# A change to a kernel

A Trainium2 kernel in Tile. Each change is traced through the code before it is run; then its result is given, and at the end why.

## The inputs

From the reference program:

~~~python
D_MODEL = 2048
BATCH = 1
SEQ = 256
DEPTH = 1
SSM_WIDTH = D_MODEL // 2
SSM_GROUP = 16
SSM_GROUPS = SSM_WIDTH // SSM_GROUP
SSM_STATE = 64
DT_MIN = 0.001
DT_MAX = 0.1
ATTN_HEADS = 8
HEAD_DIM = 128
ATTN_WIDTH = ATTN_HEADS * HEAD_DIM
MOBA_BLOCK = 256
MOBA_TOPK = 3
Q_BLOCK = 128
REL_BUCKETS = 32
REL_MAX_DIST = 128
D_FF = 4 * D_MODEL
N_MOD = 6
EPS = 1e-6
NEG_INF = -1e30
IN_WIDTH = SSM_WIDTH + 3 * ATTN_WIDTH + 2 * D_MODEL
kernel_name = "hybrid_s5_moba_gated_block"
_drawn_inputs = setup_inputs
def setup_inputs(seed: int = 0) -> dict:
    key = jax.random.key(seed)
    ks = jax.random.split(key, 24)
    f32 = jnp.float32
    nrm = lambda k, shape, s: jax.random.normal(k, shape, f32) * s
    n_idx = jnp.arange(SSM_STATE, dtype=f32)
    a_re = -0.5 + nrm(ks[4], (DEPTH, SSM_GROUPS, SSM_STATE), 0.01)
    a_im = math.pi * n_idx + nrm(ks[5], (DEPTH, SSM_GROUPS, SSM_STATE), 0.01)
    log_dt = jax.random.uniform(ks[6], (DEPTH, SSM_GROUPS), f32,
                                math.log(DT_MIN), math.log(DT_MAX))
    return {
        "x": nrm(ks[0], (BATCH, SEQ, D_MODEL), 1.0),
        "c": nrm(ks[1], (BATCH, D_MODEL), 1.0),
        "rel_bias": nrm(ks[2], (REL_BUCKETS, ATTN_HEADS), 0.5),
        "w_ada": nrm(ks[3], (DEPTH, D_MODEL, N_MOD * D_MODEL), 0.5 * D_MODEL ** -0.5),
        "b_ada": nrm(ks[7], (DEPTH, N_MOD * D_MODEL), 0.02),
        "norm_mix_g": 1.0 + nrm(ks[8], (DEPTH, D_MODEL), 0.02),
        "w_in": nrm(ks[9], (DEPTH, D_MODEL, IN_WIDTH), D_MODEL ** -0.5),
        "ssm_a_re": a_re,
        "ssm_a_im": a_im,
        "ssm_log_dt": log_dt,
        "ssm_b_re": nrm(ks[10], (DEPTH, SSM_GROUPS, SSM_STATE, SSM_GROUP), (2 * SSM_GROUP) ** -0.5),
        "ssm_b_im": nrm(ks[11], (DEPTH, SSM_GROUPS, SSM_STATE, SSM_GROUP), (2 * SSM_GROUP) ** -0.5),
        "ssm_c_re": nrm(ks[12], (DEPTH, SSM_GROUPS, SSM_GROUP, SSM_STATE), (2 * SSM_STATE) ** -0.5),
        "ssm_c_im": nrm(ks[13], (DEPTH, SSM_GROUPS, SSM_GROUP, SSM_STATE), (2 * SSM_STATE) ** -0.5),
        "ssm_d": nrm(ks[14], (DEPTH, SSM_WIDTH), 1.0),
        "w_glu": nrm(ks[15], (DEPTH, SSM_WIDTH, SSM_WIDTH), SSM_WIDTH ** -0.5),
        "b_glu": nrm(ks[16], (DEPTH, SSM_WIDTH), 0.02),
        "w_proj_ssm": nrm(ks[17], (DEPTH, SSM_WIDTH, D_MODEL), SSM_WIDTH ** -0.5),
        "w_proj_attn": nrm(ks[18], (DEPTH, ATTN_WIDTH, D_MODEL), ATTN_WIDTH ** -0.5),
        "w_out": nrm(ks[19], (DEPTH, D_MODEL, D_MODEL), D_MODEL ** -0.5),
        "norm_mlp_g": 1.0 + nrm(ks[20], (DEPTH, D_MODEL), 0.02),
        "w_ff1": nrm(ks[21], (DEPTH, D_MODEL, D_FF), D_MODEL ** -0.5),
        "w_ff2": nrm(ks[22], (DEPTH, D_FF, D_MODEL), D_FF ** -0.5),
        "norm_final_g": 1.0 + nrm(ks[23], (D_MODEL,), 0.02),
    }
def setup_inputs(seed=0):
    import zlib
    import numpy as np
    out = dict(_drawn_inputs(seed))
    spreads = {}
    factors = {'rel_bias': 3.412,
     'norm_mix_g': 8.0,
     'ssm_a_re': 64.0,
     'ssm_a_im': 64.0,
     'ssm_log_dt': 64.0,
     'ssm_b_re': 64.0,
     'ssm_b_im': 64.0,
     'ssm_c_re': 64.0,
     'ssm_c_im': 64.0,
     'w_glu': 2.732,
     'b_glu': 64.0,
     'norm_mlp_g': 6.184,
     'norm_final_g': 8.323}
    for name, (base, spread) in spreads.items():
        noise = np.random.default_rng([zlib.crc32(name.encode()), seed]).standard_normal(out[name].shape)
        drawn = base * np.exp(spread * noise) if base else spread * noise
        out[name] = __import__('jax').numpy.asarray(drawn.astype(out[name].dtype))
    for name, factor in factors.items():
        out[name] = (out[name] * factor).astype(out[name].dtype)
    return out
~~~

## The kernel

This version passes the check below. Parts that the changes do not touch are left out, as marked.

~~~python
import math
from contextlib import ExitStack, nullcontext
import numpy as np
import concourse.bacc as bacc
import concourse.bass as bass
import concourse.tile as tile
from concourse import mybir
from concourse.bass_utils import run_bass_kernel_spmd as _run
from concourse.masks import make_identity
F32 = mybir.dt.float32
F32R = mybir.dt.float32r
I32 = mybir.dt.int32
# ... lines 13 to 15 left out
P = 128
S = 256
D = 2048
KT = D // P
# ... lines 20 to 29 left out
PI2 = float(np.float32(np.round((2 * math.pi - PI1) * 2.0 ** 20) / 2.0 ** 20))
PI3 = 2 * math.pi - PI1 - PI2
SIN2PI = 2.0 * math.pi * (1.0 - 2.0 ** -21)
GELU_A = math.sqrt(0.044715)
GELU_B = math.sqrt(2.0 / math.pi)
VL = 383
# ... lines 36 to 49 stand in the diff
RS2 = .8
SEGS = ((2, 0, 2), (3, 0, 4), (4, 0, 4), (0, 2, 6), (1, 2, 6), (2, 2, 8), (3, 4, 8), (4, 4, 10), (0, 6, 10),
        (1, 6, 12), (2, 8, 12), (3, 8, 14), (4, 10, 16), (3, 14, 16), (0, 10, 16), (1, 12, 16), (2, 12, 16))
XP = ((0, 4), (4, 8), (8, 12), (12, 14), (14, 16))
RAT = 1.5
RSS = .43
# ... lines 56 to 59 left out
NB = 10
# ... lines 61 to 69 left out
class Kern:
    def __init__(self, ctx, tc, a, out):
        self.tc, self.nc, self.a, self.out = tc, tc.nc, a, out
        e = ctx.enter_context
        self.cp = e(tc.tile_pool(name="cp", bufs=1))
        self.big = e(tc.tile_pool(name="big", bufs=1))
        self.wp = e(tc.tile_pool(name="wp", bufs=3))
        self.ps = e(tc.tile_pool(name="ps", bufs=1, space=bass.MemoryType.PSUM))
        self.dr = e(tc.tile_pool(name="dr", bufs=1, space=bass.MemoryType.DRAM))
        self.lanes = {}
        self.early = True
        self.sown = self.seed = None
        self.pool8 = None
        self.last = self.gate = self.hgate = self.agate = None
        self.gates = []
        self.done = []
    def hot(self):
        return self.tc.high_priority(offset=HOT)
    def bank(self, name):
        return self.ps.tile([P, 512], F32, name=name, tag="mm", bufs=5)
    def four(self, name):
        if self.pool8 is None:
            return [self.bank(f"{name}{b}") for b in range(4)]
        self.pool8 = not self.pool8
        n = 1 if self.pool8 else 4
        return [(self.bank if b >= 4 - n else self.aux)(f"{name}{b}") for b in range(4)]
    def aux(self, name):
        return self.ps.tile([P, 512], F32, name=name, tag="ax", bufs=3)
    def tmp(self, name):
        return self.bank(name) if self.early else self.aux(name)
    def slot(self, tag, shape, dt=F32, name=None):
        return self.big.tile(shape, dt, name=name or tag, tag=tag, bufs=1)
    def a2(self, name):
        self.ahl = self.slot("AHL", [P, KT, 2, S], F32R, name=name)
        self.ah, self.al = self.ahl[:, :, 0, :], self.ahl[:, :, 1, :]
    def after(self, ins=None):
        return self.tc.issue_after(ins.ins) if ins else nullcontext()
    def pin(self, ins):
        return self.tc.keep_in_program_order(ins)
# ... lines 109 to 115 stand in the diff
                ln[0].pop(0)()
    def flush(self, *names):
        for n in names or list(self.lanes):
            while self.lanes[n][0]:
                self.lanes[n][0].pop(0)()
    def load(self, src, kt, c0):
        w = self.wp.tile([P, 1024], F32, name="wraw", tag="wraw", bufs=7)
        with self.after(self.last if self.early else None):
            self.last = self.nc.sync.dma_start(w, src[kt * P:(kt + 1) * P, c0:c0 + 1024])
        return w
    def split(self, hi, lo, src):
        with self.after(self.hgate):
            h = self.nc.scalar.copy(hi, src)
        with self.after(self.gate):
            s = self.nc.vector.tensor_sub(lo, src, hi.bitcast(F32))
# ... lines 131 to 137 stand in the diff
                if homes and n in homes:
                    hi, lo = homes[n]()
                else:
                    hi = self.wp.tile([P, 1024], F32R, name="whi", tag="whi", bufs=4)
                    lo = self.wp.tile([P, 1024], F32R, name="wlo", tag="wlo", bufs=4)
                self.gate, self.hgate = self.gates.pop(0) if self.gates else (None, None)
                self.split(hi, lo, w)
                self.gate = self.hgate = None
            yield kt, hi, lo
            self.step()
    def seeded(self, name, seeds):
        if self.sown:
            banks, self.sown = self.sown, None
            return banks
        banks = self.four(name)
        for bank, (old, view) in zip(banks, seeds or ()):
            with self.hot():
                self.seed = self.nc.scalar.copy(view(bank), old)
        return banks
    def tile_t(self, banks, hi, lo, xh, xl, first, last, turn=None, blks=range(8)):
        nc = self.nc
        for blk in blks:
            o = banks[blk // 2][:, (blk % 2) * S:(blk % 2 + 1) * S]
            c = slice(blk * P, (blk + 1) * P)
            with self.after(turn):
                nc.tensor.matmul(o, hi[:, c], xh, start=first and blk % 2 == 0, stop=False, skip_group_check=True)
            nc.tensor.matmul(o, hi[:, c], xl, start=False, stop=False, skip_group_check=True)
            self.mm = nc.tensor.matmul(o, lo[:, c], xh, start=False, stop=last, skip_group_check=True)
    def gemm_t(self, src, kts, c0, xh, xl, koff=0, mid=None, seeds=None, pre=None):
        banks = self.seeded("pt", seeds)
        n = len(kts)
        for i, (kt, hi, lo) in enumerate(self.stream(src, kts, c0)):
            turn = pre(kt) if pre else None
            if mid and i == n // 2:
                mid()
            self.tile_t(banks, hi, lo, xh[:, kt - koff, :], xl[:, kt - koff, :], not seeds and i == 0, i == n - 1, turn)
        return banks
    def gemm_2(self, src, kts, c0s, xh, xl, pre):
        banks = [[self.bank(f"pt{b}") for b in range(4)], [self.aux(f"pu{b}") for b in range(3)]]
        for i, (kt, hi, lo) in enumerate(self.stream(src, kts, c0s)):
            x, y, last = xh[:, kt, :], xl[:, kt, :], i >= 2 * len(kts) - 2
            self.tile_t(banks[i % 2], hi, lo, x, y, i < 2, last, blks=range(6 if i == 1 else 8))
            if i == 0:
                mm = self.mm
            if i == 1:
                pre((mm, self.mm))
                banks[1].append(self.bank("pu3"))
                self.tile_t(banks[1], hi, lo, x, y, True, last, blks=range(6, 8), turn=self.mm)
        return banks
    def stream2(self, src, kts, c0):
        for k0 in kts[::2]:
            with self.tc.high_priority(offset=OFF):
                w = self.wp.tile([P, 1024], F32, name="wraw", tag="wraw", bufs=7)
                self.last = self.nc.sync.dma_start(
                    w.rearrange("p (k n) -> p k n", k=2),
                    src[k0 * P:(k0 + 2) * P, c0:c0 + 512].rearrange("(k p) n -> p k n", p=P))
                hi = self.wp.tile([P, 1024], F32R, name="whi", tag="whi", bufs=4)
                lo = self.wp.tile([P, 1024], F32R, name="wlo", tag="wlo", bufs=4)
                self.gate, self.hgate = self.gates.pop(0) if self.gates else (None, None)
                self.split(hi, lo, w)
                self.gate = self.hgate = None
            yield k0, hi, lo
            self.step()
    def gemm_w(self, src, kts, c0, x2):
        nc = self.nc
        banks = self.four("pw")
        n = len(kts) // 2
        for i, (k0, hi, lo) in enumerate(self.stream2(src, kts, c0)):
            for b in range(4):
                c = [slice(k * 512 + b * P, k * 512 + (b + 1) * P) for k in range(2)]
                for k in range(2):
                    nc.tensor.matmul(banks[b], hi[:, c[k]], x2[:, k0 + k].rearrange("p h s -> p (h s)"),
                                     start=i + k == 0, stop=False, skip_group_check=True)
                for k in range(2):
                    self.mm = nc.tensor.matmul(banks[b][:, 0:S], lo[:, c[k]], x2[:, k0 + k, 0, :], start=False,
                                               stop=i == n - 1 and k == 1, skip_group_check=True)
        return banks
    def homes(self, at, tags):
# ... lines 216 to 226 left out
    def gemm_h(self, src, kts, c0, xh, xl, homes, tail, side=3, turns=((), ())):
        nc = self.nc
        banks = [self.bank(f"pn{b}") for b in range(4)]
        n = len(kts)
        def dot(t, s, i, kt, hi, lo):
            at = [z for j, z in turns[t] if i >= j][-1:]
            o, tk, c = banks[t * 2 + s], slice(t * P, (t + 1) * P), slice(s * 512, (s + 1) * 512)
            with self.after(self.turned[at[0]] if at else last):
                nc.tensor.matmul(o, xh[:, kt, tk], hi[:, c], start=i == 0, stop=False)
            nc.tensor.matmul(o, xl[:, kt, tk], hi[:, c], start=False, stop=False)
            self.mm = nc.tensor.matmul(o, xh[:, kt, tk], lo[:, c], start=False, stop=i == n - 1)
        held, last = [], None
        for i, unit in enumerate(self.stream(src, kts, c0, homes)):
            if i == n - tail - 2:
                self.lanes["ada"][1] = 0.0
            for t in range(2):
                if t and i >= n - tail:
                    held.append((i,) + unit)
                    continue
# ... lines 246 to 256 left out
    def gemm_e(self, src, kts, c0, xh, xl, homes, koff):
        nc = self.nc
        n = len(kts)
        def dot(o, t, c, i, kt, hi, lo, last=None):
            tk, kx = slice(t * P, (t + 1) * P), kt - koff
            with self.after(last):
                nc.tensor.matmul(o, xh[:, kx, tk], hi[:, c], start=i == 0, stop=False)
            nc.tensor.matmul(o, xl[:, kx, tk], hi[:, c], start=False, stop=False)
            self.mm = nc.tensor.matmul(o, xh[:, kx, tk], lo[:, c], start=False, stop=i == n - 1)
        first = [(self.bank("pe0"), slice(0, 512)), (self.aux("pe1"), slice(512, 1024))]
        held = []
        for i, unit in enumerate(self.stream(src, kts, c0, homes)):
            held.append((i,) + unit)
            for o, c in first:
                dot(o, 0, c, *held[-1])
        last = self.mm
        yield first
        then = []
        for name, c in (("pe2", slice(0, 512)), ("pe3", slice(512, 768)), ("pe4", slice(768, 1024))):
            o = (self.aux(name) if name == "pe3" else self.bank(name))[:, 0:c.stop - c.start]
            for u in held:
                dot(o, 1, c, *u, last=last)
            then.append((o, c))
        yield then
    def gemm_n(self, src, kts, c0, xh, xl, koff=0, tail=1, seeds=None, pre=None):
        nc = self.nc
        banks = self.seeded("pn", seeds)
        n = len(kts)
        held, prev = [], None
        for i, unit in enumerate(self.stream(src, kts, c0)):
            u = (i,) + unit
            held.append(u)
            turn = pre(unit[0]) if pre else None
            for t in range(2):
                if t and n - tail <= i < n - 1:
                    continue
                tk = slice(t * P, (t + 1) * P)
                for s in range(2):
                    o = banks[t * 2 + s]
                    c = slice(s * 512, (s + 1) * 512)
                    for q, kt, hi, lo in held if t else [u]:
                        kx = kt - koff
                        with self.after(prev if tail > 1 and i == n - 1 and t + s else turn):
                            nc.tensor.matmul(o, xh[:, kx, tk], hi[:, c], start=q == 0 and not seeds, stop=False,
                                             skip_group_check=bool(seeds))
                            nc.tensor.matmul(o, xl[:, kx, tk], hi[:, c], start=False, stop=False,
                                             skip_group_check=bool(seeds))
                            self.mm = last = nc.tensor.matmul(o, xh[:, kx, tk], lo[:, c], start=False, stop=q == n - 1,
# ... lines 305 to 309 left out
    def wide(self, *tags):
        out = []
        for tag in tags:
            n = {"VT": 4, "QT": 4}.get(tag, 2)
            t = self.slot(tag, [P, n, 1024], name="w" + tag)
            out += [t[:, i] for i in range(n)]
        return out
# ... lines 317 to 323 stand in the diff
                with self.after(self.last):
                    self.last = nc.sync.dma_start(w, self.a["wa0"][kt, j, i])
                ws.append(w.rearrange("p (k n) -> p k n", k=8))
        for j in (1, 0):
            p = bank[:, P * j:P * (j + 1)]
            with self.after(turns[1 - j]):
# ... lines 330 to 336 left out
            with self.after(self.root):
                self.scopy = nc.scalar.copy(acc, p)
            pc = bank[:, 256 + j:257 + j]
            self.adac = nc.tensor.matmul(pc, acc, self.ones[:, 0:1], start=True, stop=True, skip_group_check=True)
            with self.after(behind):
                dones[j](pc)
    def ada_two(self, dones):
        nc = self.nc
        st = {}
        own = self.wide("VT", "QT")
        def load(j, i):
            w = st[j, i] = own.pop(0)
            with self.after(self.last):
                self.last = nc.sync.dma_start(w, self.a["wa1"][j, i])
        def total(j, i):
            w = st.pop((j, i)).rearrange("p (k n) -> p k n", k=4)
            if i == 0 and j == 1:
                st["p"] = self.bank("adap")
            p = st["p"][:, 0:256]
            with self.after(self.mm):
# ... lines 357 to 360 left out
            if i == 3:
                acc = self.s4[:, 768 + 256 * j:1024 + 256 * j]
                with self.hot():
                    nc.scalar.copy(acc, p)
# ... lines 365 to 371 left out
    def ada_job(self, vec, k0, n, done):
        nc, v = self.nc, self.nc.vector
        pc = self.cp.tile([P, 2 * n], F32, name="pc", tag=f"pc{n}", bufs=3)
        st = {}
        def load(i):
            w = st[i] = self.wp.tile([P, 1024], F32, name="wraw", tag="wraw", bufs=7)
            r0 = vec * D + (k0 + i // 2) * P
            with self.after(self.last):
                ld = nc.sync.dma_start(w, self.a["wat"][r0:r0 + P, (i % 2) * 1024:(i % 2 + 1) * 1024])
            if self.early:
                self.last = ld
        def total(i):
            w = st.pop(i)
            with self.after(self.agate or (None if self.early else self.done[-1][0])):
                v.scalar_tensor_tensor(w, w, 1.0, self.cb[:, (i % 2) * 1024:(i % 2 + 1) * 1024], op0=OP.mult,
                                       op1=OP.mult, accum_out=pc[:, i:i + 1])
            if i == 2 * n - 1:
                s = self.cp.tile([P, n], F32, name="pcs", tag=f"pcs{n}", bufs=2)
                v.tensor_add(s, pc[:, 0::2], pc[:, 1::2])
                done(s)
# ... lines 392 to 399 left out
    def cb_part(self, i, gate=None):
        p = self.aux("adab")
        for k in range(4):
            self.nc.tensor.transpose(p[:, k * P:(k + 1) * P], self.rc[:, 4 * i + k:4 * i + k + 1].to_broadcast([P, P]),
                                     self.ident)
        with self.after(gate):
            self.nc.scalar.copy(self.cb[:, 512 * i:512 * i + 512], p)
    def ada_bcast(self, cols, dst, gate=None):
        p = self.aux("adab")
        for i in range(4):
            with self.after(gate):
                self.nc.tensor.transpose(p[:, i * P:(i + 1) * P], cols[:, i:i + 1].to_broadcast([P, P]), self.ident)
        self.nc.scalar.copy(dst, p)
    def col(self, name, n):
        return self.cp.tile([P, n], F32, name=name, tag=name)
    def consts(self):
# ... lines 416 to 427 left out
        self.id2 = self.col("id2", 64)
        v.tensor_add(self.id2, self.ident[:, 0:64], self.ident[:, 64:128])
# ... lines 430 to 432 left out
    def rows(self):
        nc, a = self.nc, self.a
        self.cols = self.col("cols", 136)
        nc.gpsimd.dma_start(self.cols, a["cols"])
        self.gmix = self.cols[:, 0:16]
        self.gmlp = self.cols[:, 16:32]
        self.bglu = self.cols[:, 32:40]
        self.bada = [self.cols[:, 40 + 16 * i:56 + 16 * i] for i in range(6)]
    def load_x(self):
        self.x = self.slot("X16", [P, 2, D], name="x")
        def piece(t, c):
            with self.after(None if self.early else self.last):
                self.nc.sync.dma_start(self.x[:, t, c], self.a["x"][0, t * P:(t + 1) * P, c])
        return [lambda t=t, c=c: piece(t, slice(c, c + 1024)) for c in (0, 1024) for t in range(2)]
    def rstd(self, ss, n, name, base=None):
# ... lines 448 to 451 left out
        nc.vector.tensor_scalar(v, ss, 1.0 / D, EPS if base is None else base, op0=OP.mult, op1=OP.add)
# ... lines 453 to 458 left out
    def rest(self, parts, name):
        b = self.col(name, 1)
        self.nc.vector.reduce_sum(b, parts, axis=AX.X)
        self.nc.vector.tensor_scalar(b, b, 1.0 / D, EPS, op0=OP.mult, op1=OP.add)
        return b
    def norm1(self):
        nc, v = self.nc, self.nc.vector
        x = self.x
        p = self.bank("ss")[:, 0:S]
        jk = self.slot("S1", [P, KT, S], name="junk")
        for i, (k0, k1) in enumerate(XP):
            sq = nc.scalar.activation(jk[:, k0:k1], x[:, k0:k1], AF.Square)
            m = (k1 - k0) // 2
            v.tensor_add(jk[:, k0:k0 + m], jk[:, k0:k0 + m], jk[:, k0 + m:k1])
            for k in range(k0, k0 + m):
                with self.after(self.bv if i == 3 else None):
                    nc.tensor.matmul(p, self.ones, jk[:, k], start=k == 0, stop=k1 == KT and k == k0 + m - 1)
# ... lines 476 to 481 left out
        nc.scalar.copy(sb, p)
        q = self.bank("sst")
# ... lines 484 to 486 left out
        q = self.bank("rb")
        for t in range(2):
            nc.tensor.transpose(q[:, t * P:(t + 1) * P], r[:, t:t + 1].to_broadcast([P, P]), self.ident)
# ... lines 490 to 492 left out
    def scale_x(self, kts):
        x = self.x[:, kts[0]:kts[-1] + 1, :]
        self.nc.vector.tensor_mul(x, x, self.R[:, None, :].to_broadcast([P, len(kts), S]))
    def make_h0(self, kt, A, B):
        nc, v = self.nc, self.nc.vector
        h = self.big.tile([P, 2, S], F32, name="htmp", tag="htmp", bufs=1)
        a, b, x = A[:, kt:kt + 1], B[:, kt:kt + 1], self.x[:, kt, :]
        hh = nc.scalar.activation(self.ah[:, kt, :], x, AF.Identity, scale=a, bias=b)
        v.tensor_scalar(h[:, 0], x, a, b, op0=OP.mult, op1=OP.add)
        self.h0 = (v.tensor_sub(self.al[:, kt, :], h[:, 0], self.ah[:, kt, :].bitcast(F32)), hh)
        self.done.append(self.h0)
    def make_h1(self, kts, A, B):
        nc, v = self.nc, self.nc.vector
        for ks in self.pairs(kts):
            o = slice(ks[0], ks[-1] + 1)
            h = self.big.tile([P, 2, S], F32, name="htmp", tag="htmp", bufs=1)
            with self.after(self.done[-1][0]):
                self.scale_x(ks)
            for k, kt in enumerate(ks):
                nc.scalar.activation(h[:, k, :], self.x[:, kt, :], AF.Identity, scale=A[:, kt:kt + 1],
                                     bias=B[:, kt:kt + 1])
            self.split(self.ah[:, o, :], self.al[:, o, :], h)
    def bias_prep(self):
# ... lines 516 to 521 left out
        nc.gpsimd.tensor_copy(rw.rearrange("b (r h) -> b r h", h=H), rb[:, None, :].to_broadcast([32, P // H, H]))
        p = self.bank("bv")
# ... lines 524 to 528 left out
    def bias_load(self):
        self.tz = self.slot("S5", [P, H, S], name="tz")
        s = self.scr
        for g in range(8):
            src = bass.AP(tensor=s.tensor, offset=s.offset + 127 - 16 * g, ap=[[H * VL - 1, 16], [VL, H], [1, S]])
            self.nc.gpsimd.dma_start(self.tz[16 * g:16 * g + 16], src)
# ... lines 535 to 561 left out
        are, aim, ldt = par[:, 0:32], par[:, 32:64], par[:, 64:96]
# ... lines 563 to 587 left out
    def ssm_sines(self):
# ... lines 589 to 592 left out
        with self.after(self.done[-1][1]):
# ... lines 594 to 602 left out
        pre = tmp(7)
        v.tensor_add(pre, tmp(4), sh)
# ... lines 605 to 612 left out
    def ssm_ratio(self):
# ... lines 614 to 616 left out
        are, aim = par[:, 0:32], par[:, 32:64]
        pre, pim, t, den = tmp(7), self.Aim[:, 0], tmp(9), tmp(8)
# ... lines 619 to 623 left out
        v.tensor_mul(fr, pre, are)
# ... lines 625 to 628 left out
        v.tensor_mul(t, pre, aim)
        v.tensor_sub(fi, fi, t)
        v.tensor_mul(fi, fi, den)
        self.fr, self.fi = fr, fi
    def ssm_load(self):
        self.spar = self.s4[:, 0:96]
        self.nc.gpsimd.dma_start(self.spar, self.a["spar"][:, 0:96])
        self.d2 = self.col("d2", 32)
# ... lines 637 to 645 stand in the diff
        self.cc = self.slot("QT", [P, 2, 32, 4, 16], name="cc")
        for i in range(2):
            self.nc.scalar.activation(self.cc[:, i, :, 0, :], self.ct[:, i], AF.Copy, scale=1.0 - 2.0 * i)
    def cmul(self, orr, oi, ar, ai, xr, xi, neg=False):
        v = self.nc.vector
        n = int(np.prod(xr.shape[2:]))
        sh = list(xr.shape)
        t1, t2 = [self.tt[:, i, 0:32 * n] for i in range(2)]
        if len(sh) == 3:
            t1, t2 = [z.rearrange("p (j q) -> p j q", q=16) for z in (t1, t2)]
            bc = lambda s: s[:, :, None].to_broadcast(sh)
        else:
            t1, t2 = [z.rearrange("p (j k q) -> p j k q", k=sh[2], q=16) for z in (t1, t2)]
            bc = lambda s: s[:, :, None, None].to_broadcast(sh)
# ... lines 660 to 663 left out
    def parts(self, build, part):
        ops = []
        def job(i):
            if i == 0:
                ops.extend(build(part))
            with self.after(self.done[-1][0]):
                for op in ops[2 * i:2 * i + 2]:
                    op()
        return [lambda i=i: job(i) for i in range(3)]
    def ssm_build1(self, part):
# ... lines 674 to 686 left out
    def ssm_build2(self, i, b):
        nc = self.nc
        self.VT = self.bp.rearrange("p i j s c -> p i j (s c)")
        p = self.aux("trv")
        for k in range(8):
            for h in range(2):
                q = slice(64 * h, 64 * h + 64)
                nc.tensor.matmul(p[q, k * 64:(k + 1) * 64], self.VT[q, i, 8 * b + k, :], self.ident[q, q],
                                 start=True, stop=True)
        nc.scalar.copy(self.VT[:, i, 8 * b:8 * b + 8, :], p.rearrange("q (k n) -> q k n", n=64))
    def ssm_build3(self, part):
        c = self.cc
        A1, A2 = [(self.Are[:, k], self.Aim[:, k]) for k in range(2)]
        if part == 0:
            return self.cmul(c[:, 0, :, 1], c[:, 1, :, 1], *A1, c[:, 0, :, 0], c[:, 1, :, 0], neg=True)
        else:
# ... lines 703 to 712 stand in the diff
                nc.scalar.copy(nr[:, i], self.cmp[:, 2 + i, 8 * b:8 * b + 8, None, :].to_broadcast([P, 8, 4, 16]))
        def block(b):
            nr = self.tt[:, b % 2].rearrange("p (i j s c) -> p i j s c", i=2, s=4, c=16)
            js = slice(8 * b, 8 * b + 8)
            p = self.aux("rk")
            for k in range(8):
                for i in range(2):
                    for h in range(2):
                        q = slice(64 * h, 64 * h + 64)
                        nc.tensor.matmul(p[q, k * 64:(k + 1) * 64], nr[q, i, k].rearrange("p s c -> p (s c)"),
                                         self.cc[q, i, 8 * b + k].rearrange("p s c -> p (s c)"),
                                         start=i == 0, stop=i == 1)
            pv = p.rearrange("q (k n) -> q k n", n=64)
# ... lines 726 to 744 stand in the diff
        for ks in self.pairs(kts):
            p = self.tmp("trh")
            for k, kt in enumerate(ks):
                for t in range(2):
                    self.nc.tensor.transpose(p[:, k * S + t * P:k * S + (t + 1) * P],
                                             x[:, t, kt * P:(kt + 1) * P], self.ident)
            yield p
    def put_h(self, x, kts):
        self.xr = self.slot("RT", [P, 8, S], name="xr")
        for ks, p in zip(self.pairs(kts), self.make_h_t(x, kts)):
            self.nc.scalar.copy(self.xr[:, ks[0] - kts[0]:ks[-1] + 1 - kts[0], :], p.rearrange("p (k s) -> p k s", s=S))
    def make_h(self, kts, A, B):
        nc = self.nc
        for ks in self.pairs(kts):
            h = self.big.tile([P, 2, S], F32, name="htmp", tag="htmp", bufs=1)
            for k, kt in enumerate(ks):
                nc.scalar.activation(h[:, k, :], self.xr[:, kt - kts[0], :], AF.Identity,
                                     scale=A[:, kt:kt + 1], bias=B[:, kt:kt + 1])
            o = slice(ks[0], ks[-1] + 1)
            self.split(self.ah[:, o, :], self.al[:, o, :], h)
    def attn1(self, h):
# ... lines 766 to 772 left out
        st = self.cp.tile([P, 6], F32, name="ast", tag="ast", bufs=2)
        for i, c, z in ((0, slice(0, 128), self.tz[:, h, 128:256]), (1, slice(128, 384), self.tz[:, h, :])):
            v.tensor_tensor_reduce(s[:, c], p[:, c], z, -scale, 3e38, OP.add, OP.min, accum_out=st[:, i:i + 1])
        for i, c in enumerate((slice(0, 128), slice(128, 384))):
# ... lines 777 to 781 left out
    def attn2(self, h):
# ... lines 783 to 787 left out
        nc.scalar.copy(pT, p2[:, 0:384])
    def attn3(self, h):
# ... lines 790 to 796 left out
        nc.scalar.copy(self.yatt[:, h, :], p3[:, 0:S])
    def attn_jobs(self):
# ... lines 799 to 804 left out
        for h in range(H):
            jobs.append(job((self.attn2, h)))
            jobs.append(job((self.attn3, h), (self.attn1, h + 2)) if h + 2 < H else job((self.attn3, h)))
        return jobs
    def hop(self, out, q):
        for j4 in range(4):
            for s in range(4):
                for h in range(2):
                    u = self.U2[64 * h + 16 * s:64 * h + 16 * s + 16, j4, :]
                    y = (self.yT if out else self.uT)[32 * j4 + 16 * h:32 * j4 + 16 * h + 16, s]
# ... lines 815 to 819 left out
    def hop_out(self):
        self.yT = self.slot("S3", [P, 4, 8, 64], name="yT")
        self.hop(True, self.nc.gpsimd)
    def ssm_start(self):
        self.rw = self.slot("SV", [P, 4, 512], name="rw")
        self.sri = self.slot("S5", [P, 2, 2, 512], name="sri")
        self.nc.vector.memset(self.sri.rearrange("p e i (j c) -> p (e i j) c", c=64)[:, :, 0:1], 0.0)
        self.nc.vector.memset(self.rw[:, 3].rearrange("p (k c) -> p k c", c=64)[:, :, 0:1], 0.0)
    def ssm_table(self, b):
        nc, v = self.nc, self.nc.vector
        if b == 0:
            self.tbl = self.slot("S3", [P, 2, 2, 512], name="tbl")
        cs, sn = self.tbl[:, b % 2, 0], self.tbl[:, b % 2, 1]
        v.tensor_mul(sn.rearrange("p (k c) -> p k c", c=64), self.cvec[:, None, :].to_broadcast([P, 8, 64]),
                     self.g[:, b::4, None].to_broadcast([P, 8, 64]))
# ... lines 835 to 857 left out
    def ssm_in(self, b):
# ... lines 859 to 868 left out
        nc.scalar.copy(dk.rearrange("p (k c) -> p k c", c=64)[:, :, 1:64],
                       self.mag4[:, b::4, None].to_broadcast([P, 8, 63]))
# ... lines 871 to 876 left out
    def ssm_scan(self, b):
# ... lines 878 to 884 left out
        lo = lambda z: f(z)[:, :, 0:63]
        hi = lambda z: f(z)[:, :, 1:64]
        v.tensor_mul(hi(sr), lo(wr), lo(cs))
        v.tensor_mul(lo(t1), lo(wi), lo(sn))
        v.tensor_sub(hi(sr), hi(sr), lo(t1))
        v.tensor_mul(hi(si), lo(wr), lo(sn))
        v.tensor_mul(lo(t1), lo(wi), lo(cs))
        v.tensor_add(hi(si), hi(si), lo(t1))
    def ssm_ys(self, b):
        nc = self.nc
        p = self.aux("ys")
        for k in range(8):
            c = slice(k * 64, (k + 1) * 64)
            j = 4 * k + b
            for i in range(3):
                for h in range(2):
# ... lines 901 to 904 left out
                    else:
                        nc.tensor.matmul(p[q, c], self.RT[q, j, :], self.U2[q, b, c], start=False, stop=True)
        nc.scalar.copy(self.U2[:, b, :], p)
    def ssm_gelu(self):
        nc, v = self.nc, self.nc.vector
        for h in range(4):
            y = self.U2[:, h, :]
            t = self.big.tile([P, 512], F32, name="gt", tag="htmp", bufs=1)
            with self.after(self.done[-1][1]):
# ... lines 914 to 918 left out
    def body(self):
        nc, a, v = self.nc, self.a, self.nc.vector
        with self.hot():
# ... lines 922 to 930 left out
            x = self.x = self.slot("X16", [P, KT, S], name="xt")
            for k0, k1 in XP:
                nc.sync.dma_start(x[:, k0:k1, :], a["xt"][:, k0:k1, :])
            self.ident = self.col("ident", P)
            make_identity(nc, self.ident)
            self.cz = self.tz0[:, 1536:2048].rearrange("p (k m) -> p k m", k=KT)
# ... lines 937 to 942 left out
        A1, B1 = self.col("A1", KT), self.col("B1", KT)
        A2, B2 = self.col("A2", KT), self.col("B2", KT)
# ... lines 945 to 959 left out
        win = a["w_in"][0]
        with self.tc.high_priority(offset=OF1):
# ... lines 962 to 965 left out
            self.a2("ah")
            one0 = lambda kt: {1: fin_scale(1, A1, lambda: self.gmix, kt, 1), 0: fin_shift(0, B1, kt, 1)}
            self.ada_one(0, self.aux("adap"), one0(0), (self.sst, self.sst), self.x0)
            self.make_h0(0, A1, B1)
            with self.after(self.h0[0]):
                v.tensor_copy(self.R, self.rb[:, 0:S])
        self.gates = [(self.h0[0], self.scopy), (self.h0[0], self.h0[1])]
        def one(turns):
# ... lines 974 to 979 stand in the diff
        two, two_load, two_total = self.ada_two((fin_scale(1, A1, lambda: self.gmix, 2, 2), fin_shift(0, B1, 2, 2)))
# ... lines 981 to 1002 stand in the diff
            if part and "p" not in gpart:
                gpart["p"] = self.slot("S4", [P, 8, S], name="gp")
            if not part:
                self.ga = self.slot("X16", [P, KT, S], name="ga")
            t = gpart["p"] if part else self.ga
            return [(t[:, 2 * b:2 * b + 2, :], pair) for b in range(4)]
        gpart = {}
# ... lines 1010 to 1016 stand in the diff
            v.tensor_add(s, acc, self.bada[vec][:, 4 * ch:4 * ch + 4])
            return s
        def fin_g1(ch):
            def f(acc):
                g1t[ch] = gcol(2, ch, acc)
            return f
        def g1_row(ch):
            while ch not in g1t:
                self.lanes["ada"][0].pop(0)()
# ... lines 1026 to 1028 left out
        late = self.ahead(mod2(0) + mod2(1) + sum([self.ada_job(2, 4 * ch, 4, fin_g1(ch)) for ch in range(4)], [])
                          + mod2(2) + mod2(3))
        ready = {0, 1}
        def need(kt):
            while kt not in ready:
                self.lanes["ada"][0].pop(0)()
        cols = (1024, 2048, 3072, 0, 4096)
        begun = set()
        homes = (lambda: qk_home(0), lambda: qk_home(1), v_home, u_home, lambda: g_home(True))
        def qkvu(which, k0, k1, pre=None, after=None):
            old = homes[which]() if which in begun else None
            gemm = self.gemm_n if which == 2 else self.gemm_t
            pre = pre or need
            def hook(kt):
                turn = pre(kt)
                if kt == k0 + 1 and after in begun and self.pool8 is not None:
                    self.sown = self.seeded("pn" if after == 2 else "pt", homes[after]())
# ... lines 1046 to 1055 stand in the diff
                fin(acc)
                self.make_h1(range(k0, k0 + 2), A1, B1)
                ready.update((k0, k0 + 1))
                if k0 == 4:
                    self.lanes["ada"][1] = R1
                if k0 == KT - 2:
                    self.lanes["ada"][1] = R3
                    self.lanes["ssm"][1] = SR2
            return f
        chain = sum([self.ada_job(1, k0, 2, fin_scale(1, A1, lambda: self.gmix, k0, 2))
# ... lines 1066 to 1095 stand in the diff
                                                       lambda: self.ssm_trigs((0, 1))], 0.7)
            if n == NB:
                self.pool8 = None
        self.flush("ssm", "tab")
        ga = self.ga
        self.asc = ga[:, 8:14, :].rearrange("p k s -> p (k s)").rearrange("p (i n) -> p i n", i=2)
        self.yatt = self.slot("T", [P, 8, S], name="yatt")
        gb = self.slot("S1", [P, KT, S], name="gb")
# ... lines 1104 to 1109 left out
        for b in range(4):
            bgl += [lambda b=b: self.ssm_in(b), lambda b=b: scan(b)]
            if b:
                bgl.append(lambda b=b: self.ssm_ys(b - 1))
            if b < 2:
                bgl.append(lambda b=b: table(b + 2))
        bgl.append(lambda: self.ssm_ys(3))
        bgl.append(self.ssm_gelu)
        bgl.append(self.hop_out)
        self.lane("m", self.attn_jobs() + [self.ssm_start], RAT, -2.0)
        self.lanes["ada"][1] = RS0
        def to_ssm():
            self.flush("m")
            self.lane("m", bgl, RSS)
            self.lanes["ada"][1] = RS1
        for i in range(1, 4):
            if i == 3:
                self.lanes["ada"][1] = RS2
            dst, c0 = ((ga, 4096), (ga, 5120), (gb, 6144), (gb, 7168))[i]
            banks = self.gemm_t(win, range(KT), c0, self.ah, self.al, mid=to_ssm if i == 1 else None)
            for b in range(4):
                nc.scalar.copy(dst[:, (i % 2) * 8 + 2 * b:(i % 2) * 8 + 2 * b + 2, :],
                               banks[b].rearrange("p (k s) -> p k s", s=S))
        self.flush("m")
        self.lanes["ada"][1] = RPA
        def sig(t, q):
            d = t[:, 4 * q:4 * q + 4, :].rearrange("p k s -> p (k s)")
            with self.after(self.done[-1][1]):
                nc.scalar.activation(d, d, AF.Sigmoid)
        self.lane("sig", [lambda t=t, q=q: sig(t, q) for t in (gb, ga) for q in range(4)], 1.0)
        yh = self.slot("SV", [P, 8, S], F32R, name="yh")
        yl = self.slot("S5", [P, 8, S], F32R, name="yl")
# ... lines 1142 to 1152 left out
        self.gate, self.hgate = self.done[-4]
# ... lines 1154 to 1156 left out
        banks = self.gemm_t(a["w_glu"][0], range(8), 0, yy[:, 0], yy[:, 1])
# ... lines 1158 to 1169 left out
        mh, ml = self.ah, self.al
# ... lines 1171 to 1179 left out
        self.lane("x", self.load_x(), .25, -.5)
        self.lane("g1", [lambda ch=ch: g1_row(ch) for ch in range(4)], .25)
        self.lanes["ada"][1] = RWO
# ... lines 1183 to 1185 left out
        for cg in range(2):
            if cg:
                self.pin(nc.scalar.activation(self.col("dum1", 1), self.eps, AF.Sqrt))
            if cg:
                parts = self.gemm_h(a["w_out"][0], range(KT), cg * 1024, mh, ml, self.homes(
                    KT - TW, ("VT", "QT", "T", "SV", "S3", "RT", "S5")), TW,
                                    turns=((), ((KT - 3, 1),)))
                banks = next(parts)
            else:
                banks = self.gemm_n(a["w_out"][0], range(KT), cg * 1024, mh, ml)
# ... lines 1196 to 1213 left out
        def norm2(t, turn):
            add1(t)
            turn()
            with self.hot():
# ... lines 1218 to 1223 left out
                for c in range(2):
                    trh.append(self.tmp("trh"))
# ... lines 1226 to 1229 left out
            def piece(c):
                tk = slice(t * P, (t + 1) * P)
                with self.hot():
                    h = self.big.tile([P, 4, P], F32, name="htmp", tag="htmp", bufs=1)
# ... lines 1234 to 1238 left out
                return self.done[-1]
# ... lines 1240 to 1242 left out
        next(parts)
        h01 = []
        piece1 = norm2(1, lambda: h01.append(piece0(1)))
# ... lines 1246 to 1248 left out
        self.gates = [(None, None)] + [(scaled[0], None)] * 2 + [(scaled[0], roots[0])] * 2 + [(h01[0], h00[1])]
        self.gates += [(scaled[1], self.square), (scaled[1], roots[1])]
        g2b = self.slot("S3", [P, D], name="g2b")
        def fin_g2(ch):
            return lambda acc: self.ada_bcast(gcol(5, ch, acc), g2b[:, ch * 512:(ch + 1) * 512])
        late2 = self.ahead(sum([self.ada_job(5, 4 * ch, 4, fin_g2(ch)) for ch in range(4)], []))
# ... lines 1255 to 1337 left out
        parts = []
# ... lines 1339 to 1394 left out
def _layouts(i):
    f = lambda n: np.asarray(i[n])[0]
    cols = [f("norm_mix_g").reshape(16, P), f("norm_mlp_g").reshape(16, P), f("b_glu").reshape(8, P),
# ... lines 1398 to 1427 left out
~~~

## The check

Each version is built for the chip and then run in the instruction-level simulator with its race detector on. The run must end, and the outputs must be finite and agree with the reference within bounds. A version can fail by a data race, a semaphore race, a deadlock, NaN or inf, wrong values, a read of memory that it has not written, or a refusal by the build. The simulator fills memory that was never written with NaN and refuses most reads of bytes that still belong to an earlier tile. Tile gives a tile its slot at its first write; tiles of one tag take their slots in the order in which the code first writes them, while other ready work may be reordered; a deadlock over slots is found when the kernel is built. The race detector takes semaphore waits and drains, with what follows from them, as order. Queue order serves between TensorE's matmuls and transposes, except in the row-tile case below; on another engine it does not order a compute instruction's write after an earlier compute instruction's read, whatever the distance. It also counts as data races, when nothing orders them, two engines on one PSUM bank and 32-partition quadrant, reads included; two matmuls from different row tiles of one tiling mode into one bank and quadrant; and two Pool instructions in which different Q7 cores both read or both write the same 16 partitions, the cores being counted from each operand's start partition. A wait on an engine's compute instruction covers its earlier compute instructions. Most reads of SBUF or PSUM bytes last written under another tensor's name are refused, padding included.

## Change 1, to the kernel above

~~~diff
--- before.py
+++ after.py
@@ -36,14 +36,14 @@
 OFF = 300
 HOT = 4000
 OF1 = 3000
-SR1 = .36
+SR1 = .22
 SR2 = 1.4
 SC = 0.0
 NS = 2
 SL = 3
 R0 = 1.25
 R1 = .92
-R3 = .1
+R3 = .05
 R4 = .9
 RS0 = 1.0
 RS1 = .25
@@ -109,7 +109,7 @@
     def lane(self, name, jobs, rate, credit=0.0):
         self.lanes[name] = [list(jobs), rate, credit]
     def step(self):
-        for ln in self.lanes.values():
+        for ln in list(self.lanes.values()):
             ln[2] = min(ln[2] + ln[1], 3.0)
             while ln[0] and ln[2] >= 1.0:
                 ln[2] -= 1.0
@@ -131,7 +131,10 @@
         self.done.append((s, h))
         return s
     def stream(self, src, kts, c0, homes=None):
-        tiles = [(kt, c0) for kt in kts] if isinstance(c0, int) else [(kt, c) for kt in kts for c in c0]
+        if kts is None:
+            tiles = c0
+        else:
+            tiles = [(kt, c0) for kt in kts] if isinstance(c0, int) else [(kt, c) for kt in kts for c in c0]
         for n, (kt, c) in enumerate(tiles):
             with self.tc.high_priority(offset=OFF):
                 w = self.load(src, kt, c)
@@ -317,7 +320,7 @@
     def ada_one(self, kt, bank, dones, turns, behind=None):
         nc = self.nc
         ws = []
-        own = self.wide("S5", "RT") if kt else None
+        own = self.wide("S5", "S3") if kt else None
         for j in (1, 0):
             for i in range(2):
                 w = own.pop(0) if own else self.wp.tile([P, 1024], F32, name="wraw", tag="wraw", bufs=7)
@@ -637,9 +640,12 @@
         self.nc.gpsimd.dma_start(self.d2, self.a["spar"][:, 96:128])
     def ssm_load_bc(self):
         self.cmp = self.slot("S5", [P, 4, 32, 16], name="cmp")
-        self.ct = self.slot("RT", [P, 2, 32, 16], name="ct")
         with self.after(self.last):
             self.nc.sync.dma_start(self.cmp[:, 0:2], self.a["bt"])
+        self.lane("ct", [self.ssm_load_c, lambda: None, self.ssm_cc], 1.0)
+    def ssm_load_c(self):
+        self.ct = self.wp.tile([P, 1024], F32, name="wraw", tag="wraw", bufs=7).rearrange(
+            "p (i j c) -> p i j c", i=2, c=16)
         with self.after(self.last):
             self.nc.sync.dma_start(self.ct, self.a["ct"])
     def ssm_cc(self):
@@ -703,10 +709,6 @@
             return self.cmul(c[:, 0, :, 2:4], c[:, 1, :, 2:4], *A2, c[:, 0, :, 0:2], c[:, 1, :, 0:2], neg=True)
     def ssm_build4(self):
         nc, v = self.nc, self.nc.vector
-        def diag():
-            self.RT = self.slot("RT", [P, 32, 64], name="rt")
-            v.tensor_mul(self.RT, self.id2[:, None, :].to_broadcast([P, 32, 64]),
-                         self.d2[:, :, None].to_broadcast([P, 32, 64]))
         def spread(b):
             nr = self.tt[:, b % 2].rearrange("p (i j s c) -> p i j s c", i=2, s=4, c=16)
             for i in range(2):
@@ -726,19 +728,21 @@
             for s in range(4):
                 o = self.RT[:, js, 16 * s:64]
                 v.scalar_tensor_tensor(o, pv[:, :, 0:64 - 16 * s], self.rmask[:, s:s + 1], o, op0=OP.mult, op1=OP.add)
-        def first():
-            diag()
-            spread(0)
         def rest(b):
             if b < 3:
                 spread(b + 1)
             block(b)
-        return [first] + [lambda b=b: rest(b) for b in range(4)]
+        return [lambda: spread(0)] + [lambda b=b: rest(b) for b in range(4)]
+    def ssm_diag(self):
+        self.RT = self.slot("RT", [P, 32, 64], name="rt")
+        self.nc.vector.tensor_mul(self.RT, self.id2[:, None, :].to_broadcast([P, 32, 64]),
+                                  self.d2[:, :, None].to_broadcast([P, 32, 64]))
     def ssm_builds(self):
-        return ([self.ssm_load_bc] + [lambda: None] * 2 + [self.ssm_cc]
-                + sum([self.parts(self.ssm_build1, i) for i in range(4)], [])
-                + sum([self.parts(self.ssm_build3, i) for i in (0, 1)], [])
-                + [lambda i=i, b=b: self.ssm_build2(i, b) for i in range(2) for b in range(4)] + self.ssm_build4())
+        return ([self.ssm_load_bc, lambda: None]
+                + sum([self.parts(self.ssm_build1, i) for i in (0, 1)], [])
+                + sum([self.parts(self.ssm_build3, i) for i in (0, 1)], []) + self.ssm_build4() + [self.bias_load]
+                + sum([self.parts(self.ssm_build1, i) for i in (2, 3)], [])
+                + [lambda i=i, b=b: self.ssm_build2(i, b) for i in range(2) for b in range(4)])
     def pairs(self, kts):
         return [kts[i:i + 2] for i in range(0, len(kts), 2)]
     def make_h_t(self, x, kts):
@@ -974,6 +978,8 @@
             with self.tc.high_priority(offset=OF1):
                 with self.after(self.h0[0]):
                     self.scale_x(range(1, 2))
+                with self.after(self.done[-1][0]):
+                    self.ssm_diag()
                 self.ada_one(1, self.bank("adap"), one0(1), turns)
                 self.make_h0(1, A1, B1)
             self.gates = [(self.h0[0], self.scopy), (self.h0[0], self.h0[1])]
@@ -981,22 +987,24 @@
         def second(i):
             with self.tc.high_priority(offset=OF1):
                 turn = None
-                for z in two[4 * i:4 * i + 4]:
+                for z in two[4 * i - 8:4 * i - 4] if i < 4 else ():
                     two_load(*z)
-                for z in two[4 * i - 4:4 * i] if i else ():
+                for z in two[4 * i - 16:4 * i - 12] if i > 3 else ():
                     turn = two_total(*z)
-                if i == 2:
+                if i == 5:
                     self.make_h1(range(2, 4), A1, B1)
             return turn
         self.qk = self.slot("S1", [P, 2, 8, S], name="qk")
         self.v = self.slot("SV", [P, 2, 1024], name="v")
-        self.uT = self.slot("S3", [P, 4, 8, 64], name="uT")
+        self.uT = None
         pair = lambda p: p.rearrange("p (k s) -> p k s", s=S)
         def qk_home(i):
             return [(self.qk[:, i, 2 * b:2 * b + 2, :], pair) for b in range(4)]
         def v_home():
             return [(self.v[:, b // 2, (b % 2) * 512:(b % 2 + 1) * 512], lambda p: p) for b in range(4)]
         def u_home():
+            if self.uT is None:
+                self.uT = self.slot("S3", [P, 4, 8, 64], name="uT")
             return [(self.uT[:, :, 2 * b:2 * b + 2, :], lambda p: p.rearrange("p (k c s) -> p s k c", k=2, s=4))
                     for b in range(4)]
         def g_home(part):
@@ -1010,7 +1018,8 @@
         def evac(homes, banks):
             for (d, view), bank in zip(homes, banks):
                 with self.hot():
-                    nc.scalar.copy(d, view(bank))
+                    c = nc.scalar.copy(d, view(bank))
+            return c
         g1t = {}
         def gcol(vec, ch, acc):
             s = self.cp.tile([P, 4], F32, name="gc", tag=f"gc{ch}", bufs=1)
@@ -1046,10 +1055,25 @@
                     self.gates = [(None, None), (None, self.seed)]
                 return turn
             banks = gemm(win, range(k0, k1), cols[which], self.ah, self.al, seeds=old, pre=hook)
-            self.gates = []
             with self.after(self.seed if self.sown else None):
-                evac(g_home(False) if which == 4 and k1 == KT else homes[which](), banks)
+                c = evac(g_home(False) if which == 4 and k1 == KT else homes[which](), banks)
             begun.add(which)
+            return c
+        def units_ug(pre):
+            order = [(3, 0), (3, 1), (4, 0), (4, 1), (3, 2), (3, 3), (4, 2), (4, 3)]
+            banks = {}
+            for i, (kt, hi, lo) in enumerate(self.stream(win, None, [(kt, cols[w]) for w, kt in order])):
+                w = order[i][0]
+                turn = pre(kt)
+                if w not in banks:
+                    banks[w] = self.four("pt")
+                self.tile_t(banks[w], hi, lo, self.ah[:, kt, :], self.al[:, kt, :], kt == 0, kt == 3, turn)
+                if i == 5:
+                    evac(u_home(), banks[3])
+                    self.sown = self.seeded("pt", homes[0]())
+                    self.gates = [(None, None)] * 2 + [(None, self.seed)]
+            evac(g_home(True), banks[4])
+            begun.update((3, 4))
         def fin_h(k0):
             fin = fin_shift(0, B1, k0, 2)
             def f(acc):
@@ -1066,30 +1090,37 @@
                      + self.ada_job(0, k0, 2, fin_h(k0)) for k0 in range(4, KT, 2)], [])
         self.lane("ada", [], 0.0)
         pairs = self.gemm_2(win, range(2), cols[0:2], self.ah, self.al, one)
+        self.gates = [(None, None)] * 2
         for w in range(2):
-            evac(qk_home(w), pairs[w])
+            self.gates.append((None, evac(qk_home(w), pairs[w])))
             begun.add(w)
         turn = {}
         def early(kt):
             i = turn["n"] = turn.get("n", -1) + 1
-            if i in (0, 1, 2):
+            if i in (2, 3, 4):
                 return second(i)
-            if i == 3:
+            if i == 5:
+                turn["t"] = second(i)
                 self.early = False
                 ready.update((2, 3))
                 self.lane("ada", self.ahead(chain) + late, R0, 1.0)
+                return turn["t"]
         def par(f):
             with self.after(self.done[-1][0]):
                 f()
         self.lane("par", [lambda: par(self.ssm_angles), lambda: par(self.ssm_exps)] + [lambda: None] * 4
                   + [lambda: par(self.ssm_sines), lambda: par(self.ssm_ratio)], 1.0)
-        def ready_bias():
-            self.bias_load()
+        def built():
             self.lanes["ada"][1] = R4
-        self.lane("ssm", [lambda: None] * SL + self.ssm_builds() + [ready_bias], SR1, SC)
+        self.lane("ssm", [lambda: None] * SL + self.ssm_builds() + [built], SR1, SC)
         self.pool8 = True
         for n, u in enumerate(SEGS):
-            qkvu(*u, pre=early if n < 2 else None, after=SEGS[n + 1][0] if n < NB else None)
+            if n == 0:
+                self.gates += [(None, None), (None, qkvu(*u, pre=early))]
+                units_ug(early)
+            if n < 3:
+                continue
+            qkvu(*u, after=SEGS[n + 1][0] if n < NB else None)
             if n == 13:
                 self.hop_in()
                 self.lane("tab", [lambda: None] * 4 + [lambda: self.ssm_table(0), lambda: self.ssm_table(1),
~~~

### Trace

1. Hunks in order.
- Rates `SR1` and `R3` fall.
- `step` iterates over a copy of the lanes.
- `stream` accepts a ready list when `kts is None`.
- `ada_one` takes "S5","S3" in place of "S5","RT".
- `ct` moves from slot "RT" to a `wraw` tile, loaded by a new lane "ct".
- `diag` becomes `ssm_diag`, called inside `one`.
- `ssm_builds` is reordered, with `bias_load` in the middle.
- `second` runs for i = 2..5 with shifted slices.
- `uT` is made lazily.
- `evac` and `qkvu` return the last copy, and `qkvu` no longer clears `gates`.
- `units_ug` interleaves the u and g units, using two sets from `four` (PSUM tags "mm", 5 bufs, and "ax", 3 bufs).
- The `SEGS` loop runs n = 0, then `units_ug`, then n ≥ 3.

2. Lane copy. `ssm_load_bc` runs inside `step` and adds lane "ct". A dict that grew during iteration would raise an error. `for ln in list(self.lanes.values())` closes it.

3. Is `ct` loaded and `cc` made before their readers? With `SR1 = .22`, the fourth ssm job (`ssm_load_bc`) runs when .22n ≥ 4, at n = 19. Lane "ct" at rate 1.0 then runs the load at 20, nothing at 21 and `ssm_cc` at 22. The first `ssm_build1` job comes at n = 28, and `ssm_build3` comes later still. The `wraw` tile holds 1024 floats, and 2·32·16 = 1024, so the shape fits. That closes.

4. Slots "RT", "S3", "S5". `rt` needs 32·64·4 = 8 KiB. `wide("S3")` gives 2·1024·4 = 8 KiB, equal to `uT` at 4·8·64·4. In code order wS3 comes before uT, because `one` runs in `gemm_2` and `u_home` first runs in `units_ug`. `ssm_diag` reads `id2` and `d2`; the call to `ssm_load` is in lines left out. `bias_load` writes `tz` in "S5" before `ssm_build1` parts 2 and 3. Whether these read `cmp` is in lines left out; a later reader of `cmp` would delay `tz`, and nothing printed in those parts needs `tz`. No finding here.

5. Slices of `second`. i = 2 loads `two[0:4]` and i = 3 loads `two[4:8]`. i = 4 totals `two[0:4]` and i = 5 totals `two[4:8]`, then calls `make_h1(range(2, 4), ...)`. Each load precedes its total, and `own` has 4 + 4 entries for eight loads. Segment (2,0,2) consumes early counts 0 and 1. `units_ug` trips 0, 1, 2, 3 get counts 2, 3, 4, 5. Trip 4 is the first to use kt = 2, after `make_h1`. The data order is right.

6. Accumulation flags in `units_ug`. Units are u0, u1, g0, g1, u2, u3, g2, g3. `first` is `kt == 0` and `last` is `kt == 3`. Each bank set gets its own kt 0..3 in order, and two live tiles never share a bank. That is sound.

7. How many "mm" tiles are live? `self.pool8 = True` stands before the loop.
- Segment 0: `four` flips to False, so n = 4: four "mm". Its `evac` releases them.
- Trip 0: `banks[3] = self.four("pt")` flips to True, so n = 1: three "ax" and one "mm", which is `banks[3][3]`. It is written in trips 0, 1, 4 and 5, and released only after `evac(u_home(), banks[3])` at i == 5.
- Trip 2: `pre(kt)` runs first with count 4, so `second(4)` runs the first four totals. At `i == 0 and j == 1` it does `st["p"] = self.bank("adap")`: a second "mm".
- Still in trip 2, `banks[4] = self.four("pt")` flips to False, so n = 4: four "mm".

The sum is 1 + 1 + 4 = 6, against `bufs=5`. The tile that must wait is `banks[4][3]`, first written by blocks 6 and 7 of trip 2, provided neither of the other two goes earlier.

8. Can `adap` be released before that write? Eight totals are split four and four. `st["p"]` is made only for j == 1, i == 0, and `p = st["p"][:, 0:256]` serves both values of j. So the totals of `second(5)`, called in trip 3, use the same tile. `adap` is released only after them.

9. Can those later totals be issued ahead of the stalled write, since ready work may be reordered and they stand under `high_priority(offset=OF1)`? The totals stand in `with self.after(self.mm):`. `after` is `issue_after`, which orders the block's instructions on that engine behind the named one. At count 5, `self.mm` was last set by `tile_t` in trip 2, block 7: `o = banks[blk // 2]` with blk = 7 is `banks[4][3]`. So the totals of `second(5)` must come behind a matmul into the tile that has no slot. The body of that block (lines 357 to 360) is left out. It stands under a bank-writing `p` and an edge to a TensorE instruction, and the printed `nc.scalar.copy(acc, p)` reads the sum only at i == 3.

10. Could the other holder free a slot instead? `banks[3][3]` needs trips 4 and 5, kt = 2 and 3. Those read `self.ah[:, 2..3, :]`, written by `make_h1(range(2, 4), ...)` in `second(5)`, from A1 and B1 columns that the totals produce. The same totals block it, so there is no second way out.

11. Did the earlier order have this cycle? There `adap` was taken in unit 1 of segment 0, beside four "mm": five in all. `second(2)` ran before the first matmul of segment 1, with `self.mm` the last matmul of segment 0, which already had its bank. Segment 1 then took one "mm" after the evacuation. That order had no cycle; the new one comes from taking a four-"mm" set between the two halves of the totals.

12. Remaining places. `self.gates` holds two empty pairs, two evacuation copies, an empty pair and the segment 0 copy, for later splits. Each named copy comes earlier in code than the split that pops it. `turn["t"]` shares the dict with `turn["n"]` without clash. `self.sown` made at trip 5 flips `pool8` to True, taking three "ax" and one "mm" after the u evacuation. That fits once trips 4 and 5 can run.

13. Weighing. The slot cycle holds on every schedule: `banks[4][3]` waits for `adap` or `banks[3][3]`. `adap` waits for totals ordered behind a matmul into `banks[4][3]`, and `banks[3][3]` waits for activations made from those totals. The build allocates slots, so it should meet the cycle before any simulation. The forecast is a deadlock found when the kernel is built; the main doubt lies in lines 357 to 360, not printed.

Verdict before the run: it deadlocks (chance of passing: 8 in 100).

### Result

The version deadlocked.

~~~text
DeadlockException: Deadlock detected!
Tile rw_3955 (needed by I-3958, InstMemset from kernel.py::831) is waiting for a slot of tag 'SV' of pool 'big' (bufs=1); all of that tag's slots are held by v_245.
Tile pt0_833 (needed by I-837, InstTensorCopy from kernel.py::158) is waiting for a slot of tag 'ax' of pool 'ps' (bufs=3); all of that tag's slots are held by pt0_571, pt1_572, pt2_573.
Tile pt3_664 (needed by I-683, InstMatmult from kernel.py::166) is waiting for a slot of tag 'mm' of pool 'ps' (bufs=5); all of that tag's slots are held by adap_639, pt0_661, pt1_662, pt2_663, pt3_574.
Tile whi_860 (needed by I-862, InstTensorCopy from kernel.py::128) is waiting for a slot of tag 'whi' (without tag= or offset=, a tile's tag is its name) of pool 'wp' (bufs=4); all of that tag's slots are held by whi_635, whi_691, whi_752, whi_800.
Tile wraw_936 (needed by I-937, InstDMACopy from kernel.py::124) is waiting for a slot of tag 'wraw' (without tag= or offset=, a tile's tag is its name) of pool 'wp' (bufs=7); all of that tag's slots are held by wraw_745, wraw_841, wraw_858, wraw_888, wraw_895, wraw_898, wraw_928.
If the tiles on a line above must be live at the same time, raise bufs= for their tag or give some of them another tag.
  line 1455, in kernel: with tile.TileContext(nc, schedule_with_timeline_sim=True) as tc, ExitStack() as ctx:
~~~

## Trying a fix

Steps 7 to 10 found it. On the `mm` line, `adap_639` is the totals' bank, `pt3_574` is `banks[3][3]`, `pt0_661` to `pt2_663` begin `banks[4]`, and `pt3_664` is `banks[4][3]`. A repair must finish all totals before `banks[4]` exists.

~~~diff
--- before.py
+++ after.py
@@ -990,7 +990,7 @@
                 for z in two[4 * i - 8:4 * i - 4] if i < 4 else ():
                     two_load(*z)
-                for z in two[4 * i - 16:4 * i - 12] if i > 3 else ():
+                for z in two if i > 3 else ():
                     turn = two_total(*z)
-                if i == 5:
+                if i == 4:
                     self.make_h1(range(2, 4), A1, B1)
             return turn
@@ -1101,9 +1101,7 @@
                 return second(i)
             if i == 5:
-                turn["t"] = second(i)
                 self.early = False
                 ready.update((2, 3))
                 self.lane("ada", self.ahead(chain) + late, R0, 1.0)
-                return turn["t"]
         def par(f):
             with self.after(self.done[-1][0]):
~~~

At count 4 all eight totals now follow trip 1's last matmul, whose bank is held. `adap` can then be released, so `banks[3][3]` and the four banks of `banks[4]` make five. `make_h1` still precedes trip 4. The risk is a fault that the deadlock hid: the `ct` tile among the seven `wraw` slots, or `bias_load` placed before later `ssm_build1` parts whose reads are not printed. Passing is somewhat likelier than not. Chance of passing: 62 in 100.

The patched version passed the check.

The pass confirms that bringing the second half of the totals ahead of `banks[4]` breaks the cycle. It cures the fault; no chip ran it. It gives up the split of the totals over trips 2 and 3, and trip 3's edge behind `turn["t"]`. The cause's "must finish all totals before `banks[4]` exists" is too strong: with these tags and counts, the last use of `adap` need only come before the first write to `banks[4][3]`. The forecast's two risks did not show.

## Why change 1 failed

A tile gets its slot at its first write and gives it up after its last use, so once all slots of a tag are held, at least one holder must be able to reach its last use without waiting for the write that wants a slot. Here `with self.after(self.mm):` puts the later uses of `adap` behind that write, and every other holder waits, through `make_h1`, for what those totals give. Before the change, `second(2)` followed segment 0's matmuls, whose banks were already held, and no set of four "mm" banks was first written between the two halves of the totals.

On a chip. The build stops while the instructions are being ordered, so no program exists and nothing reaches a chip.

The trace in hindsight. Steps 7 to 10 decided it, and the holders in the message are those that step 7 counted. One count in step 12 is off: "holds two empty pairs, two evacuation copies, an empty pair and the segment 0 copy". Segment 0's two splits pop the two empty pairs before the `+=` finishes, so four entries remain; the forecast does not rest on it. Step 10 speaks of "the other holder" as if there were one, and step 13 repeats this; `banks[4][0]` to `banks[4][2]` hold slots too. They give no way out either, since their last matmuls, in trips 6 and 7, read kt = 2 and 3 from the same `make_h1`. Steps 5, 8 and 10 lean on left-out lines for the order of `two` and for the link from the totals to A1 and B1, and step 9 for the body under the `self.mm` edge. The patched version's pass agrees with that reading: the later places in the change raised no second fault.

To carry over. When a change interleaves units that take PSUM banks around a two-part job, count that tag's live tiles at each trip, and check whether every holder's last use is ordered, by `issue_after` or by its data, behind a write to the tile left without a slot.
